# A change to a kernel

A Trainium2 kernel in raw Bass. Each change is traced through the code before it is run; then its result is given, and at the end why.

## The inputs

From the reference program:

~~~python
D_MODEL = 1024
BATCH = 1
SEQ = 256
DEPTH = 1
CHUNK = 64
CONV_A_GROUPS = 8
CONV_A_GROUP_DIM = D_MODEL // 16
CONV_A_DIM = CONV_A_GROUPS * CONV_A_GROUP_DIM
CONV_A_WIDTH = 3
DN_HEADS = 4
DN_HEAD_DIM = D_MODEL // 8
DN_DIM = DN_HEADS * DN_HEAD_DIM
DN_CONV_WIDTH = 4
MIX_DIM = CONV_A_DIM + DN_DIM
IN_PROJ_DIM = 3 * CONV_A_DIM + 4 * DN_DIM + 2 * DN_HEADS
N_GROUPS = 4
EXPERTS_PER_GROUP = 8
N_EXPERTS = N_GROUPS * EXPERTS_PER_GROUP
TOP_K = 2
EXPERT_FF = D_MODEL // 2
MOE_BLOCK = 128
EPS = 1e-6
DEPTH_2 = 2
N_EVEN = (DEPTH_2 + 1) // 2
N_ODD = DEPTH_2 // 2
RET_HEADS = 4
RET_DV = D_MODEL // 2 // RET_HEADS
RET_DK = RET_DV
ROPE_BASE = 10000.0
GLA_HEADS = 4
GLA_DV = D_MODEL // 2 // GLA_HEADS
GLA_DK = GLA_DV // 2
GLA_RANK = 16
GLA_TAU = 16.0
AB_IN = sum(AB_SIZES)
HGRN_DK = 128
HGRN_HEADS = D_MODEL // HGRN_DK
HGRN_DV = D_MODEL // HGRN_HEADS
C_IN = 4 * D_MODEL
D_FF = ((8 * D_MODEL // 3 + 255) // 256) * 256
N_EXPERTS_2 = 8
_drawn_inputs = setup_inputs
def setup_inputs(seed=0):
    out = dict(first_inputs(seed))
    for name, value in second_inputs(seed + 1).items():
        if name != "x":
            out[name + "_2"] = value
    return out
def setup_inputs(seed=0):
    import zlib
    import numpy as np
    out = dict(_drawn_inputs(seed))
    spreads = {}
    factors = {'norm_mix_g_2': 2.91,
     'norm_ffn_g_2': 9.13,
     'final_norm_g_2': 8.076,
     'gla_b_a2_2': 4.074,
     'ret_norm_g_2': 22.853,
     'gla_norm_g_2': 8.0,
     'hgrn_lb_logits_2': 8.0,
     'hgrn_norm_g_2': 30.417}
    for name, (base, spread) in spreads.items():
        noise = np.random.default_rng([zlib.crc32(name.encode()), seed]).standard_normal(out[name].shape)
        drawn = base * np.exp(spread * noise) if base else spread * noise
        out[name] = __import__('jax').numpy.asarray(drawn.astype(out[name].dtype))
    for name, factor in factors.items():
        out[name] = (out[name] * factor).astype(out[name].dtype)
    return out
~~~

## The kernel

This version passes the check below. Parts that the changes do not touch are left out, as marked.

~~~python
from contextlib import ExitStack
import concourse.bass as bass
from concourse import mybir
import numpy as np
F32 = mybir.dt.float32
F32R = mybir.dt.float32r
I32 = mybir.dt.int32
ALU = mybir.AluOpType
ACT = mybir.ActivationFunctionType
AX_X = mybir.AxisListType.X
EXP_LN = "natural_log_exp_and_others"
P = 128
T = 256
NT = T // P
# ... lines 15 to 40 left out
C_DESC = C_FREQ + 1
# ... lines 42 to 45 left out
C_KEY = C_DESC + 32
C_RANK = C_KEY + 8
C_BASE = C_RANK + 8
C_SMALL_END = C_BASE + 8 * MOE2_PASSES
CONSTS = C_SMALL_END
# ... lines 51 to 62 left out
def constants():
# ... lines 64 to 72 left out
    for n, s in enumerate(LEVELS):
        both = p // (2 * s) == f // (2 * s)
        c[:, C_LEVEL + n * P:C_LEVEL + (n + 1) * P] = both & (p % (2 * s) < s) & (f % (2 * s) >= s)
# ... lines 76 to 84 left out
    c[:, C_KEY:C_KEY + 8] = np.where(np.arange(8) == 0, 1e5, -np.arange(8))
# ... lines 86 to 89 left out
def is_large(i):
    return isinstance(i, int) and 0 <= i < LOOP_FROM and ITEMS[i][1] == 96
def large_before(i):
    return sum(is_large(n) for n in range(i if isinstance(i, int) else LOOP_FROM))
# ... lines 94 to 99 left out
    def name(self, what):
        assert (self.label, what) not in self.found, (self.label, what)
        self.found[self.label, what] = self.n
    def at(self, what):
        return self.sem, self.known[self.label, what] if self.known else 1
    def last(self, back=0):
        return self.sem, self.n - back
def program(nc, known, A):
    found = {}
    ctx = ExitStack()
    with ctx:
# ... lines 111 to 124 left out
        consts = sb("consts", [P, CONSTS])
# ... lines 126 to 133 left out
        psum = ctx.enter_context(nc.psum_tensor("psum", [P, 8, 512], F32))
        eye = consts[:, C_EYE:C_EYE + P]
        group_ones = consts[:, C_GROUP:C_GROUP + P]
        causal = consts[:, C_CAUSAL:C_CAUSAL + P]
        before = consts[:, C_BEFORE:C_BEFORE + P]
        def level_mask(n):
            return consts[:, C_LEVEL + n * P:C_LEVEL + (n + 1) * P]
# ... lines 141 to 152 left out
        def bank(b, n=1):
            return psum[:, b:b + n, :].rearrange("p b c -> p (b c)")
# ... lines 155 to 160 left out
        def spread(mask, n=8):
            return mask.unsqueeze(1).to_broadcast([P, n, P])
# ... lines 163 to 176 left out
        S = {s: steps(f"{s}_scalar") for s in stages}
# ... lines 178 to 180 left out
        for m in ("moe1", "moe2"):
# ... lines 182 to 249 left out
        def _(sp):
# ... lines 251 to 257 left out
            def send_part(part, pieces, wait_before=None, after_first=None):
                for n, (name, view) in enumerate(pieces):
                    if n == DENSE_SLOTS and after_first:
                        after_first()
                    if part == "one" and n == 1:
                        sp.dma_start(consts[:, :], A["consts"]).then_inc(loaded_consts, 16)
# ... lines 264 to 287 left out
            def one(e):
                return slice(e, e + 1) if isinstance(e, int) else bass.ds(e, 1)
# ... lines 290 to 310 left out
            with sp.Fori(1, trips1) as j:
                sp.reg_alu(this_reg, j, PAIRS // 2 - 1, op=ALU.add)
# ... lines 313 to 315 left out
                for p in range(2):
# ... lines 317 to 319 left out
                    for half in range(2):
                        sp.wait_ge(moe_sems["moe1"]["up_done"], j * 4 + (2 * p + half))
# ... lines 322 to 325 left out
                    sp.wait_ge(moe_sems["moe1"]["down_done"], j * 2 + p)
                    send_down(one(second[1]), 2)
                    send_down(one(third[0]), p)
            for half in range(2):
                sp.wait_ge(moe_sems["moe1"]["up_done"], trips1 * 4 + half)
                for x in range(2):
                    send_gates(one(NE1 - 2 + x), half, x)
            sp.wait_ge(moe_sems["moe1"]["down_done"], trips1 * 2)
            send_down(one(NE1 - 1), 2)
            def after_moe1(slot):
                if slot < 6:
                    sp.wait_ge(*((moe_sems["moe1"]["up_done"], trips1 * 4 + 3) if slot < 4 else
                                 (moe_sems["moe1"]["down_done"], trips1 * 2 + 1)))
            def positions():
                sp.wait_ge(moe_sems["moe1"]["spread_added"], trips1 * 8 + 5)
                sp.dma_start(a_pos, A["positions"]).then_inc(loaded_positions, 16)
            send_part("two", TWO, after_moe1, positions)
            def moe2_load(e, at):
                what, b, n = LOADS2[at]
                c0, Q = BLOCKS2[b]
                e = slice(e, e + 1) if isinstance(e, int) else bass.ds(e, 1)
# ... lines 347 to 408 left out
        def with_gain(dve, st, gain, r, ready):
            dve.wait_ge(*ready)
            nc.vector.tensor_tensor(quarter(hT, r), quarter(xT, r),
                                    gain[:, 2 * r:2 * r + 2].unsqueeze(2).to_broadcast([P, 2, T]), ALU.mult)\
                .then_inc(*V[st].step())
            V[st].name(f"gain{r}")
        def normed(dve, st, after=lambda r: None):
            dve.wait_ge(*S[st].at("n_rstd"))
            for r in range(4):
                dve.wait_ge(*V[st].at(f"gain{r}"))
                nc.vector.tensor_tensor(quarter(hT, r), quarter(hT, r), RSTD.unsqueeze(1).to_broadcast([P, 2, T]),
# ... lines 420 to 461 left out
        def weights_hi_of(act, st, part, name, quarters, before=None):
# ... lines 463 to 624 left out
        def mixer1_tensor(pe):
# ... lines 626 to 652 left out
            for h in range(H4):
                for t in range(NT):
                    mm = nc.tensor.matmul(inst(bank(4, 2), h, t), gv[:, h, t:t + 1].to_broadcast([P, P]), causal,
# ... lines 656 to 673 left out
            for h in range(H4):
                for t in range(NT):
                    mm = nc.tensor.matmul(inst(bank(4, 2), h, t), bv[:, h, t:t + 1].to_broadcast([P, P]), eye,
# ... lines 677 to 915 left out
        def mixer1_vector(dve):
# ... lines 917 to 935 left out
            nc.vector.tensor_tensor(ht(gcol["t3"]), lg[:, 4:8, :],
                                    param("dt_bias", 4).unsqueeze(2).to_broadcast([P, H4, NT]), ALU.add)\
# ... lines 938 to 943 left out
            nc.vector.tensor_scalar(gcol["t0"], gcol["t0"], 1e37, 1.0, ALU.min, ALU.add).then_inc(*v.step())
            nc.vector.scalar_tensor_tensor(gcol["t3"], gcol["t3"], 0.0, gcol["t2"], ALU.max, ALU.add)\
                .then_inc(*v.step())
            dve.wait_ge(*v.last())
            nc.vector.reciprocal(gcol["beta"], gcol["t0"]).then_inc(*v.step())
            nc.vector.scalar_tensor_tensor(ht(gcol["g"]), ht(gcol["t3"]), -1.0,
                                           m1_g[:, 96:100].unsqueeze(2).to_broadcast([P, H4, NT]),
                                           ALU.mult, ALU.mult).then_inc(*v.step())
            v.name("g")
            for n, w in enumerate("qkv"):
                for half in range(2):
                    dve.wait_ge(*s.at(f"{w}_{half}"))
                for tap in range(4):
                    for b in range(4):
# ... lines 958 to 963 left out
                        else:
                            dve.wait_ge(*v.last(3))
                            nc.vector.scalar_tensor_tensor(out, m1_convin[:, blk, tap:tap + T], wt, out,
                                                           ALU.mult, ALU.add).then_inc(*v.step())
# ... lines 968 to 984 left out
            nc.vector.tensor_scalar(gcol["kdec1"], gcol["kdec0"], consts[:, C_HALF + 1:C_HALF + 2], None, ALU.mult)\
                .then_inc(*v.step())
            dve.wait_ge(*v.last())
            nc.vector.tensor_scalar(gcol["kdec0"], gcol["kdec0"], consts[:, C_HALF:C_HALF + 1], None, ALU.mult)\
# ... lines 989 to 999 left out
            for tap in range(3):
                for b in range(4):
# ... lines 1002 to 1004 left out
                    else:
                        dve.wait_ge(*v.last(3))
                        nc.vector.scalar_tensor_tensor(y[:, b, :], m1_ahx[:, b, tap:tap + T], w, y[:, b, :],
                                                       ALU.mult, ALU.add).then_inc(*v.step())
# ... lines 1009 to 1029 left out
            nc.vector.scalar_tensor_tensor(blocks(m1_Y), blocks(m1_Y), -1.0, spread(eye), ALU.mult, ALU.add)\
# ... lines 1031 to 1042 left out
            def by_token(out, in_, col):
                nc.vector.tensor_tensor(blocks(out), blocks(in_), gcol[col].unsqueeze(2).to_broadcast([P, 8, P]),
# ... lines 1045 to 1073 left out
            for c in range(NCH):
# ... lines 1075 to 1077 left out
                    u = per_head(m1_u)[off:off + CH, :, t * P:(t + 1) * P]
                    nc.vector.tensor_tensor(u, u, bank(4)[off:off + CH, :].rearrange("p (h n) -> p h n", n=P),
                                            ALU.subtract).then_inc(*v.step())
                    v.name(f"vn{c}")
                if c < NCH - 1:
                    dve.wait_ge(*e.at(f"Sp{c}"))
                    if c > 1:
                        dve.wait_ge(*e.at(f"o{c - 1}"))
                    for h in range(H4):
                        hs = slice(h * P, (h + 1) * P)
                        if c == 0:
                            nc.vector.tensor_copy(m1_S[0][:, hs], bank(5)[:, hs]).then_inc(*v.step())
                        else:
                            nc.vector.scalar_tensor_tensor(m1_S[c % 2][:, hs], m1_S[(c - 1) % 2][:, hs],
                                                           m1_g[:, 100 + 4 * h + c:101 + 4 * h + c], bank(5)[:, hs],
                                                           ALU.mult, ALU.add).then_inc(*v.step())
                    v.name(f"S{c}")
                    dve.wait_ge(*v.last())
            dve.wait_ge(*s.at("o_rstd"))
            yb = m1_ycat[:, HC:2 * HC]
            nc.vector.scalar_tensor_tensor(yb, bank(6, 2), param("dn_g"), m1_X, ALU.mult, ALU.mult).then_inc(*v.step())
            dve.wait_ge(*v.last())
            nc.vector.tensor_tensor(yb, yb, m1_sz, ALU.mult).then_inc(*v.step())
            v.name("y")
            add_residual(dve, st, "out1", "route1", param("ffn_g", 8))
        def add_residual(dve, st, tag, following, gain):
            for r in range(4):
                dve.wait_ge(*E[st].at(f"{tag}_{r // 2}_{r % 2}"))
                x = quarter(xT, r)
                nc.vector.tensor_tensor(x, x, bank(r).rearrange("p (b t) -> p b t", t=T), ALU.add)\
                    .then_inc(*V[st].step())
                V[st].name(f"x_{tag}_{r}")
                with_gain(dve, following, gain, r, V[st].last())
            V[st].name(f"x_{tag}")
        def residual(st, tag):
            return [V[st].at(f"x_{tag}_{r}") for r in range(4)]
        r_hrow = carve(2400, NT * D)
        r_base = 2400 + NT * D
        o_Xg, o_silu, o_hid, o_hidT, o_y = (r_base, r_base + 1024, r_base + 1536, r_base + 2048, r_base + 2560)
        x_Xg, x_silu, x_hid, x_hidT, x_y = (carve(o_Xg, 1024), carve(o_silu, 512), carve(o_hid, 512),
                                            carve(o_hidT, 512), carve(o_y, 1024))
        r_base += 3584
        x_pick, x_share, x_shareT = (carve(r_base + 256 * n, 256) for n in range(3))
# ... lines 1121 to 1127 stand in the diff
                self.experts, self.units, self.groups, self.gain, self.router = experts, units, groups, gain, router
                self.n_router = experts + groups
                self.iters, self.passes = experts // (2 * per if groups else per), -(-T // slots) if groups else MOE2_PASSES
                self.width = experts * self.passes + 2 * per
                assert self.iters % 2 == 0
                self.cell = trips[0:1, cell:cell + 1]
                self.sem = moe_sems[name]
                self.slot, self.gate = (carve(tables + n * NT * self.width, NT * self.width)
                                        .rearrange("p (t c) -> p t c", t=NT) for n in range(2))
            def by_pass(self, table):
                at = slice(self.per, self.per + self.passes * self.experts)
                return table[:, :, at].rearrange("p t (s n) -> p t s n", s=self.passes)
            def trip_count(self, eng):
                return eng.value_load(self.cell, min_val=self.iters, max_val=self.iters * self.passes)
            def banks(self, u):
                return (0, 1) if u % 2 == 0 else (4, 5)
        M1 = Moe("moe1", "route1", "moe1", 2, C1, NE1, 1, 4, param("ffn_g", 8), param("router1", 288), 0,
                 r_base + 1024)
        M2 = Moe("moe2", "route2", "moe2", 1, C2, NE2, 1, 0, param("ffn2_g", 8, 8), param("router2", 64), 1,
                 r_base - 560)
        def pick_first(dve, m, slots):
            dve.sem_inc(m.sem["pick_ready"], 1)
            C = m.slots
            for t in range(NT):
                for x in range(m.per):
                    at = (t * m.per + x) * C
                    ins = nc.vector.tensor_scalar(x_pick[:, at:at + C], consts[:, C_IOTA:C_IOTA + C],
                                                  slots[:, t, x:x + 1], None, ALU.is_equal)
            ins.then_inc(m.sem["pick_ready"], 1)
        def route_quarter(pe, m, r):
            st = m.st
            e, s, v = E[st], S[st], V[st]
            w = m.router.rearrange("p (k n) -> p k n", k=KC)
            pe.wait_ge(*v.at(f"gain{r}"))
            for k in (2 * r, 2 * r + 1):
                for t in range(NT):
                    mm = nc.tensor.matmul(bank(0)[:, t * 64:t * 64 + m.n_router], hT[:, k, t * P:(t + 1) * P],
                                          w[:, k, :], start=(k == 0 and t == 0), stop=(k == KC - 1),
                                          skip_group_check=True)
            if r == 3:
                mm.then_inc(*e.step())
                e.name("logits")
# ... lines 1170 to 1185 left out
        def route_tensor(pe, m):
# ... lines 1187 to 1189 left out
            keep_warm(2, WARM[m.name][0])
            pe.wait_ge(*v.at("chosen"))
# ... lines 1192 to 1199 left out
            keep_warm(2, WARM[m.name][1])
        def route_scalar(act, m, waits):
# ... lines 1202 to 1232 left out
            s.name("eexp")
        def route_vector(dve, m):
            st = m.st
            e, s, v = E[st], S[st], V[st]
            w = r_work
            n, g = m.experts, m.groups
            def pairs(at, k, stride=64):
                return w[:, at:at + NT * stride].rearrange("p (t c) -> p t c", t=NT)[:, :, 0:k]
            def do(ins):
                ins.then_inc(*v.step())
                dve.wait_ge(*v.last())
            def first_of_max(vals, top, cand, best, onehot, k):
                desc = consts[:, C_DESC:C_DESC + k].unsqueeze(1).to_broadcast([P, NT, k])
                do(nc.vector.reduce_max(top, vals, AX_X))
                do(nc.vector.tensor_tensor(cand, vals, top.unsqueeze(2).to_broadcast([P, NT, k]), ALU.is_equal))
                do(nc.vector.tensor_tensor(cand, cand, desc, ALU.mult))
                do(nc.vector.reduce_max(best, cand, AX_X))
                do(nc.vector.tensor_tensor(onehot, cand, best.unsqueeze(2).to_broadcast([P, NT, k]), ALU.is_equal))
            dve.wait_ge(*e.at("logits"))
            dve.wait_ge(*s.at("n_rstd"))
            lg = w[:, 128:256].rearrange("p (t c) -> p t c", t=NT)
            rstd = w[:, 544:560].rearrange("p (t c) -> p t c", t=NT)[:, :, 0:1].to_broadcast([P, NT, m.n_router])
            do(nc.vector.tensor_tensor(lg[:, :, 0:m.n_router],
                                       bank(0)[:, 0:128].rearrange("p (t c) -> p t c", t=NT)[:, :, 0:m.n_router],
                                       rstd, ALU.mult))
            ex = lg[:, :, g:g + n]
            top, best = w[:, 524:526], w[:, 526:528]
            cand = pairs(256, n)
            if g:
                oneg = pairs(384, g, 4)
                first_of_max(lg[:, :, 0:g], top, cand[:, :, 0:g], best, oneg, g)
                gd = w[:, 512:520].rearrange("p (t c) -> p t c", t=NT)
                nc.vector.tensor_tensor(gd, lg[:, :, 0:g], top.unsqueeze(2).to_broadcast([P, NT, g]), ALU.subtract)\
                    .then_inc(*v.step())
                v.name("gdiff")
                e4 = w[:, 128:256].rearrange("p (t c) -> p t c", t=NT)
                for t in range(NT):
                    lt = e4[:, t, g:g + n].rearrange("p (g c) -> p g c", g=g)
                    sel = oneg[:, t, :].unsqueeze(2).to_broadcast([P, g, n // g])
                    do(nc.vector.tensor_tensor(lt, lt, sel, ALU.mult))
                do(nc.vector.tensor_scalar(oneg, oneg, BIG, -BIG, ALU.mult, ALU.add))
                for t in range(NT):
                    lt = e4[:, t, g:g + n].rearrange("p (g c) -> p g c", g=g)
                    sel = oneg[:, t, :].unsqueeze(2).to_broadcast([P, g, n // g])
                    do(nc.vector.tensor_tensor(lt, lt, sel, ALU.add))
# ... lines 1278 to 1322 stand in the diff
            else:
                square = [P, n, n]
                key, rank, count, inner = (w[:, 700 + 8 * x:708 + 8 * x] for x in range(4))
                onehot, part = (w[:, 740 + n * n * x:740 + n * n * (x + 1)].rearrange("p (j e) -> p j e", j=n)
                                for x in range(2))
# ... lines 1328 to 1334 stand in the diff
                do(nc.vector.reduce_sum(rank, part, AX_X))
                do(nc.vector.tensor_tensor(onehot, consts[:, C_RANK:C_RANK + n].unsqueeze(2).to_broadcast(square),
# ... lines 1337 to 1343 stand in the diff
                    per_item(inner, g2[:, t, :])
                    do(nc.vector.tensor_tensor(m.by_pass(m.slot)[:, t], inner.unsqueeze(1).to_broadcast([P, m.passes, n]),
                                               base, ALU.subtract))
                    per_item(inner, gt[:, t, :])
                    do(nc.vector.tensor_copy(m.by_pass(m.gate)[:, t], inner.unsqueeze(1).to_broadcast([P, m.passes, n])))
                more = [P, m.passes - 1, n]
                beyond = w[:, 870:870 + (m.passes - 1) * n].rearrange("p (s j) -> p s j", s=m.passes - 1)
                do(nc.vector.tensor_tensor(beyond, count.unsqueeze(1).to_broadcast(more), base[:, 1:, :], ALU.is_gt))
                over = w[:, 560:560 + m.passes - 1]
                do(nc.vector.reduce_max(over, beyond, AX_X))
            do(nc.vector.reduce_sum(w[:, 540:541], over, AX_X))
            nc.vector.tensor_scalar(m.cell, w[0:1, 540:541], 1.0, float(m.iters), ALU.add, ALU.mult)\
                .then_inc(*v.step())
            v.name("trips")
            dve.wait_ge(*v.last())
        PC = 2 * C1
        q_Xg, q_hidT = x_Xg[:, 0:KC * PC], x_hidT[:, 0:4 * PC]
        q_silu, q_hid, q_y, q_shareT = (a[0:PC, :] for a in (x_silu, x_hid, x_y, x_shareT))
        def pick_block(a, t, x, stride=PC):
            return a[:, t * stride + x * C1:t * stride + (x + 1) * C1]
        def moe_tensor(pe, m):
            sem_, per, C = m.sem, m.per, m.slots
            s, v = S[m.st], V[m.st]
            def gather(i):
                pe.wait_ge(sem_["pick_ready"], i + 2)
                pe.wait_ge(sem_["gathered_kept"], i + 1)
                for k in range(KC):
                    for t in range(NT):
                        mm = nc.tensor.matmul(bank(7)[:, k * PC:(k + 1) * PC],
                                              r_hrow[:, t * D + k * P:t * D + (k + 1) * P],
                                              x_pick[:, t * PC:(t + 1) * PC], start=(t == 0), stop=(t == NT - 1))
                mm.then_inc(sem_["gathered"], 1)
            def gate_up(j, p):
                i = j * 2 + p
                pe.wait_ge(sem_["gathered_kept"], i + 2)
                pe.wait_ge(sem_["hidden_done"], i + 1)
                w = [at.rearrange("p (k n) -> p k n", n=FF1) for at in gate_at + up_at[p]]
                for half in range(2):
                    for x in range(2):
                        pe.wait_ge(gate_landed[x][half], 16 * (i + 1))
                        pe.wait_ge(up_landed[p][x][half], 16 * (j + 1))
                    for k in range(4 * half, 4 * half + 4):
                        for s in range(4):
# ... lines 1387 to 1436 left out
            def pair(j, p):
                if not isinstance(j, int) or p:
# ... lines 1439 to 1497 left out
        def moe_vector(dve, m):
            sem_, per, C = m.sem, m.per, m.slots
            def pick(i):
                for t in range(NT):
                    for x in range(per):
                        at = i * per + (per + x)
                        col = slice(at, at + 1) if isinstance(at, int) else bass.ds(at, 1)
                        ins = nc.vector.tensor_scalar(pick_block(x_pick, t, x), consts[:, C_IOTA:C_IOTA + C],
                                                      m.slot[:, t, col], None, ALU.is_equal)
                ins.then_inc(sem_["pick_ready"], 1)
            def share(i):
                for t in range(NT):
                    for x in range(per):
                        at = i * per + x
                        col = slice(at, at + 1) if isinstance(at, int) else bass.ds(at, 1)
                        ins = nc.vector.tensor_scalar(pick_block(x_share, t, x, P), consts[:, C_IOTA:C_IOTA + C],
                                                      m.slot[:, t, col], m.gate[:, t, col], ALU.is_equal, ALU.mult)
# ... lines 1515 to 1522 left out
            def add_spread(i, after=lambda r: None):
                for r in range(4):
                    dve.wait_ge(sem_["spread_done"], i * 4 + r + 2)
                    x = xT[:, 2 * r:2 * r + 2, :]
                    nc.vector.tensor_tensor(x, x, bank(5 - r % 2).rearrange("p (b t) -> p b t", t=T), ALU.add)\
# ... lines 1528 to 1535 left out
            def pair(i):
                if not isinstance(i, int) or i:
# ... lines 1538 to 1541 left out
                if not isinstance(i, int) or i:
# ... lines 1543 to 1556 left out
            nc.vector.tensor_tensor(weights[:, :, 4:8], param("final_g", 8).unsqueeze(2).to_broadcast([P, KC, 4]),
                                    param("final_g", 8).unsqueeze(2).to_broadcast([P, KC, 4]), ALU.mult)\
# ... lines 1559 to 1568 left out
        def gathers_next(i):
            return isinstance(i, int) and i + 1 < LOOP_FROM
        def has_previous(i):
            return not isinstance(i, int) or i > 0
# ... lines 1573 to 1581 left out
        def gather_bank(i):
            return 3 if isinstance(i, int) else 0
        def column(i):
            return slice(i, i + 1) if isinstance(i, int) else bass.ds(i, 1)
# ... lines 1586 to 1589 left out
        def moe2_tensor(pe):
# ... lines 1591 to 1651 left out
            def down(i, b, quarters):
                Q = BLOCKS2[b][1]
                n_c = Q // P
                pe.wait_ge(sem_["hiddenT_kept"], i * 2 + b + 2)
                for q in quarters:
                    at = LOADS2.index(("d", b, 2 * q))
                    for n in range(2):
                        pe.wait_ge(*moe2_landed(i, at + n))
                    h, j = q // 2, q % 2
                    for c in range(n_c):
                        first, last = b == 0 and q == 0 and c == 0, b == 1 and q == 3 and c == n_c - 1
                        def rows_of(half, n0, n):
                            flat = c * D + half * 512 + n0
                            size = n_c * D // 2
                            return chunk(at + flat // size)[:, flat % size:flat % size + n]
                        for tile in range(4):
                            half, a = tile // 2, tile % 2
                            x = (j * 4 + c) * P + h * MAIN + a * MORE
                            mm = nc.tensor.matmul(bank(6)[tile * MORE:(tile + 1) * MORE, :], z_hidT[:, x:x + MORE],
                                                  rows_of(half, 0, 512), start=first, stop=last)
                        if is_large(i):
                            for tile in range(4):
                                x = (8 + c) * P + q * MORE
                                mm = nc.tensor.matmul(bank(7)[tile * MORE:(tile + 1) * MORE, 0:256],
                                                      z_hidT[:, x:x + MORE],
                                                      rows_of(tile // 2, tile % 2 * 256, 256), start=first, stop=last)
                        if c == 1 and b == 0:
                            mm.then_inc(moe2_used, 1)
                    mm.then_inc(moe2_used, 1 if b == 0 else 2)
            def item(i):
                pe.wait_ge(sem_["silu_done"], i * 2 + 1)
                if not isinstance(i, int):
                    gather(i)
                    share_transposed(i)
                    spread_back(i, looped=True)
                pe.wait_ge(sem_["gathered_kept"], i * 2 + 3)
                gate_or_up(i, "g", 0, range(4))
                if isinstance(i, int) and i > 0:
                    share_transposed(i)
                    spread_back(i)
                gate_or_up(i, "g", 0, range(4, 8))
                pe.wait_ge(sem_["spread_added"], i * 4 + 5)
# ... lines 1694 to 1699 stand in the diff
                gate_or_up(i, "u", 1, range(8))
                down(i, 0, (2, 3))
                hidden_transposed(i, 1)
                if gathers_next(i):
                    gather(i + 1)
                down(i, 1, range(4))
            for w, first in (("shareT_done", 2), ("spread_done", 5), ("gathered", 1), ("hiddenT_done", 1)):
# ... lines 1707 to 1713 stand in the diff
                if r >= 1:
                    norm_tensor(pe, "final", r - 1)
            spread_back(n, final_sums)
        def gate_up_used(i, what, b):
            return moe2_used, i * len(LOADS2) + LOADS2.index((what, b, KC - 1)) + 1
        def moe2_scalar(act):
            m = M2
            sem_ = m.sem
            v = V[m.st]
            def silu(i, b):
                Q = BLOCKS2[b][1]
                act.wait_ge(*gate_up_used(i, "g", b))
                act.wait_ge(sem_["hidden_done"], i * 2 + b + 1)
                for j in range(3 if is_large(i) else 2):
                    ins = nc.scalar.activation(by_chunk(z_silu[:, j * 512:j * 512 + Q], Q), by_row(bank(j)[:, 0:Q], Q),
                                               ACT.Silu)
                ins.then_inc(sem_["silu_done"], 1)
            def keep_share(i):
                act.wait_ge(sem_["shareT_done"], i + 2)
                act.wait_ge(sem_["spread_done"], i * 4 + 1)
                nc.scalar.activation(x_shareT, bank(5)[:, 0:T], ACT.Copy).then_inc(sem_["shareT_kept"], 1)
            def keep_gathered(i):
                C = slots_of(i)
                for r in range(2):
                    act.wait_ge(sem_["gathered"], i * 2 + 2 + r)
                    kept, out = (ap.rearrange("p (k c) -> p k c", k=4)[:, :, 0:C] for ap in
                                 (z_Xg[:, r * 4 * C2:(r + 1) * 4 * C2], bank(gather_bank(i) + r)[:, 0:4 * C2]))
                    nc.scalar.activation(kept, out, ACT.Copy).then_inc(sem_["gathered_kept"], 1)
            def keep_hidden(i, b):
                Q = BLOCKS2[b][1]
                b0 = 3 if b == 0 else 0
                act.wait_ge(sem_["hiddenT_done"], i * 2 + b + 2)
                for j in range(3 if is_large(i) else 2):
                    ins = nc.scalar.activation(z_hidT[:, j * 512:j * 512 + Q], bank(b0 + j)[:, 0:Q], ACT.Copy)
                ins.then_inc(sem_["hiddenT_kept"], 1)
            def keep_y(i):
                act.wait_ge(moe2_used, (i + 1) * len(LOADS2))
                act.wait_ge(sem_["spread_done"], i * 4 + 5)
                for h in range(2):
                    ins = nc.scalar.activation(x_y[0:MAIN, h * 512:(h + 1) * 512], bank(6)[h * MAIN:(h + 1) * MAIN, :],
                                               ACT.Copy)
                ins.then_inc(sem_["y_kept"], 1)
            def item(i):
                if not isinstance(i, int):
# ... lines 1758 to 1774 left out
        def moe2_vector(dve):
            m = M2
            sem_ = m.sem
            def pick(i):
                C = slots_of(i)
                for t in range(NT):
                    ins = nc.vector.tensor_scalar(x_pick[:, t * C2:t * C2 + C], consts[:, C_IOTA:C_IOTA + C],
                                                  m.slot[:, t, column(i + 1)], None, ALU.is_equal)
                ins.then_inc(sem_["pick_ready"], 1)
            def share(i):
                C = slots_of(i - 1)
                dve.wait_ge(sem_["shareT_done"], i + 1)
                if not isinstance(i, int):
                    for t in range(NT):
                        nc.vector.memset(x_share[:, t * P + MAIN:t * P + C2], 0.0)
                for t in range(NT):
                    ins = nc.vector.tensor_scalar(x_share[:, t * P:t * P + C], consts[:, C_IOTA:C_IOTA + C],
                                                  m.slot[:, t, column(i)], m.gate[:, t, column(i)],
# ... lines 1793 to 1804 left out
            def add_spread(i, after=lambda r: None):
                for r in range(4):
                    dve.wait_ge(sem_["spread_done"], i * 4 + r + 2)
                    x = xT[:, 2 * r:2 * r + 2, :]
                    nc.vector.tensor_tensor(x, x, bank(3 + r % 2).rearrange("p (b t) -> p b t", t=T), ALU.add)\
# ... lines 1810 to 1850 left out
        class Gated:
            def __init__(self, st, tag, nb, q, k, g, v, gate, y, gain):
                self.st, self.tag, self.nb = st, tag, nb
                self.q, self.k, self.g, self.v, self.gate, self.y, self.gain = q, k, g, v, gate, y, gain
# ... lines 1855 to 1918 left out
        def gated_scalar_rows(act, x):
            s = S[x.st]
            for b in range(x.N // 512):
                act.wait_ge(*E[x.st].at(f"{x.tag}kr{b}"))
                for half in range(2):
                    nc.scalar.activation(c_kd[half][:, b * 512:(b + 1) * 512], bank(bank_of("kr") + b), ACT.Copy,
                                         scale=consts[:, C_HALF + half:C_HALF + half + 1]).then_inc(*s.step())
            s.name(x.tag + "kd")
        def gated_difference(dve, x, n):
# ... lines 1928 to 1930 left out
            edge = x.g.rearrange("p (b i) -> p b i", i=2 * size)[:, :, size - 1:size]\
                .to_broadcast([P, x.N // (2 * size), size])
# ... lines 1933 to 1935 left out
        def masked_queries(dve, x, w, out, half):
            for par in range(2):
                nc.vector.scalar_tensor_tensor(half(parity(out, par)), half(x.q),
                                               consts[:, C_HALF + par:C_HALF + par + 1], half(w),
                                               ALU.mult, ALU.mult).then_inc(*V[x.st].step())
        def gated_vector_round(dve, x, n, between=lambda: None):
# ... lines 1942 to 1947 left out
            if n == 0:
                chunks = x.g.rearrange("p (b i) -> p b i", i=CH)
                nc.vector.tensor_tensor(x.kl.rearrange("p (b i) -> p b i", i=CH),
                                        chunks[:, :, CH - 1:CH].to_broadcast([P, x.N // CH, CH]), chunks,
# ... lines 1952 to 1984 left out
        def take_scores(dve, x, n):
# ... lines 1986 to 1990 left out
            else:
                dve.wait_ge(*v.at(f"{x.tag}taken{n - 1}"))
                size = LEVELS[n - 1]
                mask = newer(level_mask(n - 1), size).bitcast(I32).unsqueeze(1)\
                    .to_broadcast([P, 8, P // (2 * size), size])
# ... lines 1996 to 2057 left out
        def attend_vector(dve, x, decay, meanwhile=None, between=lambda c: None):
            e, s, v, tag = E[x.st], S[x.st], V[x.st], x.tag
            for c in range(NCH - 1):
# ... lines 2061 to 2066 left out
                for h in range(H4):
# ... lines 2068 to 2070 left out
                    else:
                        nc.vector.scalar_tensor_tensor(c_S[c % 2][:, hs], c_S[(c - 1) % 2][:, hs], decay(h, c),
                                                       bank(4 + c % 2)[:, hs], ALU.mult, ALU.add)\
# ... lines 2074 to 2077 left out
            for t in range(NT):
# ... lines 2079 to 2083 left out
                dve.wait_ge(*s.at(tag + "gate"))
                nc.vector.tensor_tensor(y, y, by_time(x.gate, t), ALU.mult).then_inc(*v.step())
# ... lines 2086 to 2116 left out
        def mixer2_tensor(pe):
# ... lines 2118 to 2131 left out
            for n, (steps_of, name, cols_) in enumerate(((V, "n_both", n_second), (S, "n_first", n_first))):
                pe.wait_ge(*steps_of[st].at(name))
                for t in range(NT):
                    mm = nc.tensor.matmul(bank(5 - n)[:, t * P:(t + 1) * P],
                                          cols_[:, 8 * t:8 * t + 1].to_broadcast([P, P]), eye,
# ... lines 2137 to 2152 left out
            def rotate(x, name):
                for half in range(2):
                    mm = nc.tensor.matmul(bank(4 + half), consts[:, C_ROT:C_ROT + P], x[:, half * 512:(half + 1) * 512],
# ... lines 2156 to 2284 left out
        def mixer2_vector(dve):
            st = "mix2"
            e, s, v = E[st], S[st], V[st]
            def do(ins):
                ins.then_inc(*v.step())
                dve.wait_ge(*v.last())
# ... lines 2291 to 2300 left out
            for r in range(4):
                nc.vector.tensor_tensor(quarter(hT, r), quarter(hT, r), bank(5)[:, 0:T].unsqueeze(1).to_broadcast([P, 2, T]),
# ... lines 2303 to 2308 left out
            do(nc.vector.tensor_scalar(a_ang, a_ang, consts[:, C_FREQ:C_FREQ + 1], None, ALU.mult))
            magic = float(3 << 22)
            do(nc.vector.tensor_scalar(a_turn, a_ang, float(1 / (2 * np.pi)), magic, ALU.mult, ALU.add))
            do(nc.vector.tensor_scalar(a_turn, a_turn, -magic, None, ALU.add))
            for part in (6.28125, 0.0019340515136718750, 2 * np.pi - 6.28125 - 0.0019340515136718750):
                do(nc.vector.scalar_tensor_tensor(a_ang, a_turn, -float(part), a_ang, ALU.mult, ALU.add))
# ... lines 2315 to 2317 left out
            nc.vector.tensor_scalar(a_turn, a_turn, float(np.pi / 2), None, ALU.add).then_inc(*v.step())
# ... lines 2319 to 2324 left out
            for half in range(2):
                do(nc.vector.tensor_scalar(c_retk[:, half * 4:half * 4 + 4], consts[:, C_RETK:C_RETK + 4],
                                           consts[:, C_HALF + half:C_HALF + half + 1], None, ALU.mult))
# ... lines 2328 to 2330 left out
            for b in range(2):
                do(nc.vector.tensor_scalar(b_g[:, b * T:(b + 1) * T], bank(7)[:, b * T:(b + 1) * T],
                                           param("gla_b", 1, b), None, ALU.add))
# ... lines 2334 to 2342 left out
            for par in range(2):
                nc.vector.tensor_scalar(parity(c_qt, par), b_q, consts[:, C_HALF + par:C_HALF + par + 1], None,
# ... lines 2345 to 2352 left out
            for x, name in ((a_q, "q"), (a_k, "k")):
                dve.wait_ge(*e.at(f"rot{name}"))
                nc.vector.tensor_tensor(per_head(turned), per_head(bank(4, 2)), a_sin.unsqueeze(1).to_broadcast([P, H4, T]),
# ... lines 2356 to 2359 left out
                do(nc.vector.tensor_tensor(per_head(x), per_head(x), a_cos.unsqueeze(1).to_broadcast([P, H4, T]),
                                           ALU.mult))
                do(nc.vector.tensor_tensor(x, x, turned, ALU.add))
# ... lines 2363 to 2367 left out
            for h in range(H4):
                at = c_AT[:, h * T:(h + 1) * T].rearrange("p (t i) -> p t i", i=P)
                mask = consts[:, C_RET + h * P:C_RET + (h + 1) * P].unsqueeze(1).to_broadcast([P, NT, P])
# ... lines 2371 to 2373 left out
            qdec = consts[:, C_RETQ:C_RETQ + H4 * CH].rearrange("p (h i) -> p h i", h=H4)
# ... lines 2375 to 2383 left out
        def cumulate(dve, x):
            v = V[x.st]
            for c in range(x.N // CH):
                g = x.g[:, c * CH:(c + 1) * CH]
                nc.vector.tensor_tensor_scan(g, ones[:, 0:CH], g, 0.0, ALU.mult, ALU.add).then_inc(*v.step())
# ... lines 2389 to 2501 left out
        def ffn_vector(dve):
# ... lines 2503 to 2528 left out
            for b in range(4):
                x = xT[:, 2 * b:2 * b + 2, :]
                nc.vector.tensor_tensor(x, x, bank(4 + b).rearrange("p (b t) -> p b t", t=T), ALU.add)\
# ... lines 2532 to 2580 left out
        def hgrn_scalar(act):
# ... lines 2582 to 2616 left out
            for half, what, kw in ((0, "g", {}), (1, "f", {"func": ACT.Exp, "scale": -1.0}), (1, "q", {})):
                for part in range(2):
                    gated_scalar_round(act, HG[0], n)
                    keep(half, what, halves({"g": HG[0].gate, "f": HG[1].k, "q": HG[1].q}[what]), parts=(part,), **kw)
# ... lines 2621 to 2628 left out
            nc.scalar.activation(HG[0].gate, HG[0].gate, ACT.Silu).then_inc(*s.step())
# ... lines 2630 to 2633 left out
            keep(1, "g", halves(HG[1].gate), parts=(0,))
            attend_scalar(act, HG[0])
            for n in range(1, NL + 1):
                gated_scalar_round(act, HG[1], n)
                if n == 1:
                    keep(1, "g", halves(HG[1].gate), parts=(1,))
                if n == 3:
                    gated_scalar_rows(act, HG[1])
                if n == 2:
                    act.wait_ge(*s.at("hg1_1"))
                    nc.scalar.activation(HG[1].gate, HG[1].gate, ACT.Silu).then_inc(*s.step())
# ... lines 2645 to 2649 left out
        def hgrn_vector(dve):
            st = "hgrn"
            e, s, v = E[st], S[st], V[st]
            def do(ins):
                ins.then_inc(*v.step())
                dve.wait_ge(*v.last())
# ... lines 2656 to 2666 left out
            do(nc.vector.tensor_tensor(m, l0, l1, ALU.add))
            do(nc.vector.reciprocal(m, m))
            do(nc.vector.tensor_tensor(l0, l0, m, ALU.mult))
            do(nc.vector.tensor_tensor(l1, l1, m, ALU.mult))
            do(nc.vector.tensor_tensor(l1, l1, l0, ALU.add))
            do(nc.vector.tensor_tensor(c_lb, l1, l0, ALU.subtract))
            do(nc.vector.tensor_scalar(c_omlb, c_lb, -1.0, 1.0, ALU.mult, ALU.add))
# ... lines 2674 to 2743 left out
        def _(act):
# ... lines 2745 to 2747 left out
            mixer2_scalar(act, [(moe_sems["moe1"]["spread_added"], n * 4 + x) for x in range(2, 6)])
# ... lines 2749 to 2752 left out
            final_scalar(act, [(moe_sems["moe2"]["spread_added"], n * 4 + x) for x in range(2, 6)])
# ... lines 2754 to 2772 left out
def laid_out(inputs):
# ... lines 2774 to 2779 left out
    def every(v):
# ... lines 2781 to 2783 left out
    parts = {
# ... lines 2785 to 2790 left out
        "gla_b": columns(a["gla_b_a2_2"]), "a_log": every(a["dn_a_log"]), "dt_bias": every(a["dn_dt_bias"]),
# ... lines 2792 to 2797 left out
    out["consts"] = constants()
# ... lines 2799 to 2810 left out
    core = {"target_bir_lowering": False, "num_devices": 1, "dynamic_dma_scratch_size": 1024}
# ... lines 2812 to 2817 left out
~~~

## The check

Each version is built for the chip and then run in the instruction-level simulator with its race detector on. The run must end, and the outputs must be finite and agree with the reference within bounds. A version can fail by a data race, a semaphore race, a deadlock, NaN or inf, wrong values, a read of memory that it has not written, or a refusal by the build. The simulator fills memory that was never written with NaN and refuses most reads of bytes that still belong to an earlier tile.

## Change 1, to the kernel above

~~~diff
--- before.py
+++ after.py
@@ -1121,7 +1121,7 @@
         r_base += 768
         r_base += 560
         r_work = carve(r_base, 1024)
-        WARM = {"moe1": (44, 10), "moe2": (22, 4)}
+        WARM = {"moe1": (27, 7), "moe2": (13, 6)}
         class Moe:
             def __init__(self, name, st, part, per, slots, experts, units, groups, gain, router, cell, tables):
                 self.name, self.st, self.part, self.per, self.slots = name, st, part, per, slots
@@ -1278,45 +1278,48 @@
                 dve.wait_ge(*s.at("gexp"))
                 do(nc.vector.reduce_sum(w[:, 522:524], gd, AX_X))
                 do(nc.vector.reciprocal(w[:, 522:524], w[:, 522:524]))
-            one1, one2 = pairs(0, n), pairs(392, n, 40 if n <= 40 else 64)
+            both, one1, one2 = pairs(0, n), pairs(900, n, 40), pairs(392, n, 40)
             top2 = w[:, 528:530]
             first_of_max(ex, top, cand, best, one1, n)
             do(nc.vector.scalar_tensor_tensor(ex, one1, -4 * BIG, ex, ALU.mult, ALU.add))
             first_of_max(ex, top2, cand, best, one2, n)
+            do(nc.vector.tensor_tensor(both, one1, one2, ALU.add))
+            v.name("chosen")
             nc.vector.tensor_tensor(w[:, 520:522], top2, top, ALU.subtract).then_inc(*v.step())
             v.name("ediff")
-            dve.wait_ge(*s.at("eexp"))
-            do(nc.vector.tensor_scalar(w[:, 530:532], w[:, 520:522], 1.0, None, ALU.add))
-            do(nc.vector.reciprocal(w[:, 530:532], w[:, 530:532]))
-            if g:
-                do(nc.vector.tensor_tensor(w[:, 530:532], w[:, 530:532], w[:, 522:524], ALU.mult))
-            do(nc.vector.tensor_tensor(w[:, 532:534], w[:, 530:532], w[:, 520:522], ALU.mult))
-            gt = pairs(256, n)
-            do(nc.vector.memset(m.gate, 0.0))
-            do(nc.vector.tensor_tensor(gt, one1, w[:, 530:532].unsqueeze(2).to_broadcast([P, NT, n]), ALU.mult))
-            g2 = w[:, 600:600 + NT * n].rearrange("p (t c) -> p t c", t=NT)
-            do(nc.vector.tensor_tensor(g2, one2, w[:, 532:534].unsqueeze(2).to_broadcast([P, NT, n]), ALU.mult))
-            do(nc.vector.tensor_tensor(gt, gt, g2, ALU.add))
-            every = [P, NT, m.passes, n]
-            if g:
-                do(nc.vector.tensor_copy(m.by_pass(m.gate), gt.unsqueeze(2).to_broadcast(every)))
-            do(nc.vector.tensor_tensor(one1, one1, one2, ALU.add))
-            v.name("chosen")
             do(nc.vector.memset(m.slot, -1.0))
             dve.wait_ge(*e.at("counted"))
+            g2 = w[:, 600:600 + NT * n].rearrange("p (t c) -> p t c", t=NT)
+            tokens_of = w[:, 980:980 + n]
+            do(nc.vector.tensor_copy(tokens_of, bank(1)[:, 128:128 + n]))
             for t in range(NT):
                 do(nc.vector.scalar_tensor_tensor(w[:, 600 + t * n:600 + (t + 1) * n],
-                                                  bank(1)[:, 64 * t:64 * t + n], 1.0, one1[:, t, :],
+                                                  bank(1)[:, 64 * t:64 * t + n], 1.0, both[:, t, :],
                                                   ALU.add, ALU.mult))
             do(nc.vector.tensor_scalar(g2, g2, -1.0, None, ALU.add))
             pick_first(dve, m, g2)
             numbers = consts[:, C_IOTA:C_IOTA + m.passes]
+            gt = pairs(256, n)
+            def gate_values():
+                dve.wait_ge(*s.at("eexp"))
+                do(nc.vector.tensor_scalar(w[:, 530:532], w[:, 520:522], 1.0, None, ALU.add))
+                do(nc.vector.reciprocal(w[:, 530:532], w[:, 530:532]))
+                if g:
+                    do(nc.vector.tensor_tensor(w[:, 530:532], w[:, 530:532], w[:, 522:524], ALU.mult))
+                do(nc.vector.tensor_tensor(w[:, 532:534], w[:, 530:532], w[:, 520:522], ALU.mult))
+                do(nc.vector.memset(m.gate, 0.0))
+                do(nc.vector.tensor_tensor(gt, one1, w[:, 530:532].unsqueeze(2).to_broadcast([P, NT, n]), ALU.mult))
+                do(nc.vector.tensor_tensor(one2, one2, w[:, 532:534].unsqueeze(2).to_broadcast([P, NT, n]), ALU.mult))
+                do(nc.vector.tensor_tensor(gt, gt, one2, ALU.add))
+            gate_values()
             if g:
+                every = [P, NT, m.passes, n]
+                do(nc.vector.tensor_copy(m.by_pass(m.gate), gt.unsqueeze(2).to_broadcast(every)))
                 for t in range(NT):
                     do(nc.vector.scalar_tensor_tensor(m.by_pass(m.slot)[:, t], numbers.unsqueeze(2).to_broadcast([P, m.passes, n]),
                                                       -float(m.slots), g2[:, t, :].unsqueeze(1).to_broadcast([P, m.passes, n]),
                                                       ALU.mult, ALU.add))
-                do(nc.vector.reduce_max(w[:, 534:535], bank(1)[:, 128:128 + n], AX_X))
+                do(nc.vector.reduce_max(w[:, 534:535], tokens_of, AX_X))
                 over = w[:, 560:560 + m.passes - 1]
                 do(nc.vector.scalar_tensor_tensor(over, numbers[:, 1:], float(m.slots),
                                                   w[:, 534:535].to_broadcast([P, m.passes - 1]), ALU.mult, ALU.is_lt))
@@ -1328,7 +1331,7 @@
                 def per_item(out, per_expert):
                     do(nc.vector.tensor_tensor(part, onehot, per_expert.unsqueeze(1).to_broadcast(square), ALU.mult))
                     do(nc.vector.reduce_sum(out, part, AX_X))
-                do(nc.vector.scalar_tensor_tensor(key, bank(1)[:, 128:128 + n], 8.0, consts[:, C_KEY:C_KEY + n],
+                do(nc.vector.scalar_tensor_tensor(key, tokens_of, 8.0, consts[:, C_KEY:C_KEY + n],
                                                   ALU.mult, ALU.add))
                 do(nc.vector.tensor_tensor(part, key.unsqueeze(1).to_broadcast(square),
                                            key.unsqueeze(2).to_broadcast(square), ALU.is_gt))
@@ -1337,7 +1340,7 @@
                                            rank.unsqueeze(1).to_broadcast(square), ALU.is_equal))
                 per_item(inner, consts[:, C_IOTA:C_IOTA + n])
                 do(nc.vector.tensor_copy(expert_of[0:1, :], inner[0:1, :]))
-                do(nc.vector.tensor_copy(key, bank(1)[:, 128:128 + n]))
+                do(nc.vector.tensor_copy(key, tokens_of))
                 per_item(count, key)
                 base = consts[:, C_BASE:C_BASE + m.passes * n].rearrange("p (s j) -> p s j", s=m.passes)
                 for t in range(NT):
@@ -1694,6 +1697,8 @@
                 gate_or_up(i, "u", 0, range(8))
                 pe.wait_ge(sem_["silu_done"], i * 2 + 2)
                 gate_or_up(i, "g", 1, range(4))
+                if isinstance(i, int) and i == 0:
+                    pe.wait_ge(sem_["start"], 1)
                 hidden_transposed(i, 0)
                 gate_or_up(i, "g", 1, range(4, 8))
                 down(i, 0, (0, 1))
@@ -1707,7 +1712,6 @@
                 pe.sem_inc(sem_[w], first)
             pe.wait_ge(*s.at("hrow"))
             gather(0)
-            pe.wait_ge(sem_["start"], 1)
             n = moe2_items(pe, item)
             share_transposed(n)
             def final_sums(r):
~~~

### Trace

1. The hunks in order.
   - `WARM`: fewer `keep_warm(2, ...)` matmuls, bank 2.
   - Routing, `w = r_work`: `one1` moves from columns 0 to 900, `both` takes column 0, and `one2` is fixed at 392 with stride 40.
   - Same hunk: "chosen" is named earlier and the `eexp` wait later. `tokens_of` takes 980:980+n from `bank(1)`. The gate arithmetic moves after `pick_first`.
   - `reduce_max`, the `key` calculation and the `key` copy read `tokens_of` instead of `bank(1)`.
   - `moe2_tensor`: `pe.wait_ge(sem_["start"], 1)` moves from before `moe2_items` into item 0, before `hidden_transposed(0, 0)`.

2. Warm matmuls. `keep_warm(2, WARM[m.name][0])` and `[1]` show no named increment tied to the count. Its body is left out. Program order on TensorE is unchanged, and shorter runs remove only time. The remaining order must come from waits, so the moved waits matter more than the counts.

3. Do the columns fit? `r_work` has 1024 columns.
   - moe1 (n = 32): `both` spans 0:128 at stride 64, and `lg` 128:256. `cand` spans 256:384, and `oneg` 384:392.
   - `one2` is 392 + 2·40 = 472, so 392:472. `gd` is 512:520, and the scalars lie in 520:541.
   - `rstd` is 544:560, `over` begins at 560, and `g2` is 600:664.
   - `one1` is 900:980 and `tokens_of` 980:1012, inside 1024.
   - moe2 (n = 8): `g2` is 600:616, the keys 700:732, and `onehot` and `part` 740:868. `beyond` starts at 870.
   If `beyond` passed 900 it could enter `one1`. However, `one1` is last read in `gate_values()`, before `beyond` is written. `tokens_of` is last read by `tensor_copy(key, tokens_of)`, also before. No live overlap appears.

4. Does the counting matmul still find its operand? `route_tensor` waits `v.at("chosen")`; its reads are left out. The old sum stood in `pairs(0, n)`, the new one is `both = pairs(0, n)`, the same bytes. `do(...)` increments and waits, then `v.name("chosen")` records that increment. The name therefore covers the finished sum, and later code does not write 0:128.

5. Are the one-hot values intact? `first_of_max(ex, ..., one1, n)` writes `one1`. The masking reads it, and the second call writes `one2`. `both` reads each once, then `one2` is multiplied in place in `gate_values()`. Slot numbers use `both[:, t, :]`, not `one2`, so the in-place product damages nothing. The old code used `g2` as scratch for that product. Now `g2` already holds slot numbers minus one, and the scratch use is gone. `gt` becomes `one1*a + one2*b`, the same sum. It occupies the former `cand` area, whose last read was in `first_of_max`.

6. Does the later `eexp` wait leave an unprotected value? `ediff` is written at 520:522 with an increment and named. The next vector work is the memset of `m.slot`, then the counts, `tokens_of`, `g2` and `x_pick`. None writes or reads 520:522. The reads come after `dve.wait_ge(*s.at("eexp"))`. `522:524` is finished before this point for moe1. `do` on later instructions waits a greater count of the same in-order engine. The Trainium skill warns that VectorE's drain does not make a same-engine read-after-write safe; each dependent pair here has the `do` wait.

7. Can the engines wait in a circle? Vector reaches `e.at("counted")` before `eexp`. TensorE needs `chosen` for `counted`, already given. ScalarE needs `ediff` for `eexp`, also incremented before the vector wait. Neither needs anything after `gate_values()` on the printed lines. The pick increment in `pick_first` now comes earlier and asks nothing of `eexp`. No cycle closes.

8. Bank 1. TensorE may now write counts before ScalarE reaches `eexp`, since `chosen` no longer implies it. Does ScalarE read bank 1 in `route_scalar`? Its lines are left out, as are the row transposes, so this cannot be decided. Later vector reads can be followed: `tokens_of` copies 128:128+n, both `scalar_tensor_tensor` calls read 64·t:64·t+n, and each has a `do` wait. After `pick_first` no printed bank 1 read remains.

9. That matters for moved `start`. At item 0 TensorE has passed `gather(0)`, which follows picks for slot 0. `gate_or_up(0, "g", 0, range(4))` also waits `gathered_kept` for 3. `silu` shows these products in banks 0 to 2. Could they overwrite counts still being read? The old code read `bank(1)` for `key` after `pick_first`, and `start` protected it. The new reads are `tokens_of`, so the pick increment comes after the last bank 1 read. Bank 0's logits were copied to `lg` still earlier. The PSUM collision closes.

10. SBUF during early item 0. Gate matmuls make `silu(0, 0)` possible, and it writes `z_silu` while routing might still use `w`. `act.wait_ge(sem_["hidden_done"], 1)` precedes it, but who gives that first count is left out. The first up product likewise waits `spread_added` for 5, whose initial increments are unseen. `z_Xg` may be written after `gather(0)` in both versions. However, the live set after the pick now includes 900:980 and 980:988. The address of `z_Xg` is left out, so an overlap is not shown.

11. The trip count. `trip_count` loads `self.cell`, which vector writes at `v.name("trips")`. Formerly TensorE passed `start` before `moe2_items(pe, item)`. If that helper loads the cell before item 0, the load is now unordered. If it loads after the static items, item 0's `start` wait precedes it. The helper's body is left out. Items are integers below `LOOP_FROM` and a register afterwards, which is compatible with a load just before the loop. The wait executes exactly once, since `i == 0` exists only as a static item.

12. Legality and semaphores. `tokens_of` is a VectorE copy from one PSUM input to SBUF, an allowed read in fp32. The new `both` sum takes two SBUF inputs of the same start partition, so the quadrant condition is not met. The moved `start` wait remains a wait of 1, and its incrementer is untouched. It can block item 0 before `hidden_transposed`. The shown vector route finishes without needing that transpose, so this adds no visible cycle.

13. The values agree with the old arithmetic, the column ranges are disjoint while live, and bank 1 is emptied before the pick releases TensorE. The largest remaining risk is the cell load inside `moe2_items`, a possible data race. Next come unseen aliases of `z_Xg` and `z_silu`, and an unseen ScalarE read of bank 1. The riskiest printed access is the early gate product into bank 1, closed by `do(nc.vector.tensor_copy(tokens_of, bank(1)[:, 128:128 + n]))` before `pick_first(dve, m, g2)`. The forecast is that it passes.

Verdict before the run: it passes the check (chance of passing: 74 in 100).

### Result

The version passed the check.

## Why change 1 passed

A near version failed with a data race:

~~~text
PsumBankConflict: PSUM bank conflict (core 0): PE WRITE(psum) and the earlier DVE READ(psum) both use PSUM bank 1, partitions 0-31, and nothing orders them: the earlier instruction is DVE instruction #913 and engine PE is only synchronized with DVE instructions through #898.
Prior Instruction I-15950 : DVE TensorCopy wait:S[route2_vector]>=36 out=[dt.float32@arena_set+10060:[[20700, 128], [1, 8]]] in=[dt.float32@psum_set+640:[[4096, 128], [1, 8]]]  update:S[route2_vector]++1
[cut]
~~~

From that version to this one:

~~~diff
--- before.py
+++ after.py
@@ -1291,4 +1291,6 @@
             dve.wait_ge(*e.at("counted"))
             g2 = w[:, 600:600 + NT * n].rearrange("p (t c) -> p t c", t=NT)
+            tokens_of = w[:, 980:980 + n]
+            do(nc.vector.tensor_copy(tokens_of, bank(1)[:, 128:128 + n]))
             for t in range(NT):
                 do(nc.vector.scalar_tensor_tensor(w[:, 600 + t * n:600 + (t + 1) * n],
@@ -1318,5 +1320,5 @@
                                                       -float(m.slots), g2[:, t, :].unsqueeze(1).to_broadcast([P, m.passes, n]),
                                                       ALU.mult, ALU.add))
-                do(nc.vector.reduce_max(w[:, 534:535], bank(1)[:, 128:128 + n], AX_X))
+                do(nc.vector.reduce_max(w[:, 534:535], tokens_of, AX_X))
                 over = w[:, 560:560 + m.passes - 1]
                 do(nc.vector.scalar_tensor_tensor(over, numbers[:, 1:], float(m.slots),
@@ -1330,5 +1332,5 @@
                     do(nc.vector.tensor_tensor(part, onehot, per_expert.unsqueeze(1).to_broadcast(square), ALU.mult))
                     do(nc.vector.reduce_sum(out, part, AX_X))
-                do(nc.vector.scalar_tensor_tensor(key, bank(1)[:, 128:128 + n], 8.0, consts[:, C_KEY:C_KEY + n],
+                do(nc.vector.scalar_tensor_tensor(key, tokens_of, 8.0, consts[:, C_KEY:C_KEY + n],
                                                   ALU.mult, ALU.add))
                 do(nc.vector.tensor_tensor(part, key.unsqueeze(1).to_broadcast(square),
@@ -1339,5 +1341,5 @@
                 per_item(inner, consts[:, C_IOTA:C_IOTA + n])
                 do(nc.vector.tensor_copy(expert_of[0:1, :], inner[0:1, :]))
-                do(nc.vector.tensor_copy(key, bank(1)[:, 128:128 + n]))
+                do(nc.vector.tensor_copy(key, tokens_of))
                 per_item(count, key)
                 base = consts[:, C_BASE:C_BASE + m.passes * n].rearrange("p (s j) -> p s j", s=m.passes)
~~~

The place most easily broken is PSUM bank 1. Moving `pe.wait_ge(sem_["start"], 1)` into item 0 lets TensorE run the first gate products while VectorE is still in `route_vector`. `silu` reads those products from `bank(j)` for j up to 2, so bank 1 is among them. The `gather` of moe2 is left out; the printed one, of moe1, waits only for the pick and the kept-gather counts.

The line that keeps this right is `do(nc.vector.tensor_copy(tokens_of, bank(1)[:, 128:128 + n]))`. It stands before `pick_first(dve, m, g2)`, and `do` waits for its completion. The two slot-number calculations also read bank 1 before the pick. Afterwards `key` and `count` come from SBUF.

The near version lacked that copy. Its message names a VectorE `TensorCopy` from `psum_set+640`, which is bank 1 (512) plus column 128, eight elements wide: `tensor_copy(key, bank(1)[:, 128:128 + n])` with n = 8, so moe2. TensorE was synchronized only through VectorE instruction #898, while the read was #913. The write is likely a gate product; the cut message does not name it.

In the kernel before the change, the `start` wait before `moe2_items` likely protected the read; its increment is left out. The deciding rule is in the message and the PSUM page: two engines may not touch one bank and quadrant unordered.

The trace in hindsight. The forecast was right. Step 9 decided it: early gate products reach banks 0 to 2, and the `tokens_of` copy before the pick ends the bank 1 reads. Steps 1 and 2 are false in one detail: `WARM` does not shorten every run, since the second count of moe2 rises from 4 to 6. The verdict did not rest on it, because the order must come from waits either way. Steps 2, 8, 10 and 11 met left-out lines: `keep_warm`, `route_scalar`, the `z_Xg` and `z_silu` addresses, and `moe2_items`. The pass settles for the simulator that none of the aliases, the ScalarE read or the cell load raised a fault; the chip was not run.

To carry over. When a wait on a consumer engine is moved later, list every PSUM bank its newly released matmuls write, and check that every other engine's last read or write of each bank completes before the signal that still releases them.
